# A change to a kernel

A Trainium2 kernel in Tile. Each change is traced through the code before it is run; then its result is given, and at the end why.

## The inputs

From the reference program:

~~~python
D_MODEL = 1024
BATCH = 1
SEQ = 256
DEPTH = 2
CHUNK = 64
Q_BLOCK = 128
EPS = 1e-6
ROPE_THETA = 10000.0
A_HEADS = D_MODEL // 128
A_DK = 64
A_DV = 64
B_HEADS = D_MODEL // 128
B_DH = 64
C_DH = 64
C_DV = 2 * C_DH
C_HEADS = D_MODEL // C_DV
N_GROUPS = 4
EXPERTS_PER_GROUP = 8
TOP_K_IN_GROUP = 2
D_EXPERT = D_MODEL // 2
N_EVEN = (DEPTH + 1) // 2
N_ODD = DEPTH // 2
_EVEN_COLS = (A_HEADS * A_DK, A_HEADS * A_DK, A_HEADS * A_DV, A_HEADS * A_DV,
              B_HEADS * B_DH, B_HEADS * B_DH, B_HEADS * B_DH, B_HEADS)
EVEN_IN = sum(_EVEN_COLS)
EVEN_SPLITS = tuple(int(c) for c in np.cumsum(_EVEN_COLS)[:-1])
EVEN_OUT = A_HEADS * A_DV + B_HEADS * B_DH
ODD_IN = C_HEADS * (2 * C_DH + 2 * C_DH + C_DV)
ODD_OUT = C_HEADS * C_DV
kernel_name = 'hybrid_hgrn2_fox_diffattn_hmoe'
~~~

The reference program's inputs, by name, type and shape:

~~~text
x: float32 [1, 256, 1024]
positions: int32 [1, 256]
hgrn_lb_logits: float32 [2, 512]
norm_mix: float32 [2, 1024]
norm_ffn: float32 [2, 1024]
even_w_in: float32 [1, 1024, 3592]
even_w_out: float32 [1, 1024, 1024]
fox_f_bias: float32 [1, 8]
hgrn_out_norm: float32 [1, 64]
fox_q_norm: float32 [1, 64]
fox_k_norm: float32 [1, 64]
odd_w_in: float32 [1, 1024, 3072]
odd_w_out: float32 [1, 1024, 1024]
diff_q_norm: float32 [1, 64]
diff_k_norm: float32 [1, 64]
diff_lambda_q1: float32 [1, 64]
diff_lambda_k1: float32 [1, 64]
diff_lambda_q2: float32 [1, 64]
diff_lambda_k2: float32 [1, 64]
diff_subln: float32 [1, 128]
moe_router_group: float32 [2, 1024, 4]
moe_router_expert: float32 [2, 4, 1024, 8]
moe_w_gate: float32 [2, 4, 8, 1024, 512]
moe_w_up: float32 [2, 4, 8, 1024, 512]
moe_w_down: float32 [2, 4, 8, 512, 1024]
~~~

## The kernel

This version passes the check below.

~~~python
import math
from contextlib import ExitStack
import concourse.bass as bass
import concourse.tile as tile
from concourse import mybir
from concourse._compat import with_exitstack
F32 = mybir.dt.float32
BF16 = mybir.dt.bfloat16
I32 = mybir.dt.int32
AF = mybir.ActivationFunctionType
ALU = mybir.AluOpType
AX = mybir.AxisListType
PSUM = bass.MemoryType.PSUM
P = 128
D = 1024
S = 256
NT = S // P
KD = D // P
FE = 512
NE = 32
CAP = 32
NEXTRA = 16
EPS = 1e-6
NEG = -1e30
LAMBDA_INIT = 0.8 - 0.6 * math.exp(-0.3)
C_ID, C_TRI, C_CM, C_LVL, C_SEL, C_IOTA = 0, 128, 256, 384, 576, 640
C_P4, C_P8, C_HP, C_KM, C_INV, C_EPS, C_ONE = 896, 900, 908, 910, 912, 944, 945
C_N = 946
def _pi2():
    out, rest = [], 2.0 * math.pi
    for bits in (6.28125,):
        out.append(bits)
        rest -= bits
    for q in (2.0 ** -17, 2.0 ** -27):
        c = math.floor(rest / q) * q
        out.append(c)
        rest -= c
    return out + [rest]
PI2 = _pi2()
V_GM, V_GF, V_LB, V_HG, V_SUB, V_LAM, V_FB = 0, 16, 32, 40, 41, 42, 46
V_FQ, V_FK, V_DQ, V_DK, V_N = 54, 118, 182, 246, 310
@with_exitstack
def hybrid_kernel(ctx: ExitStack, tc: tile.TileContext, x, pos, vec, wr, wbf, const,
                  w_in0, w_out0, w_in1, w_out1, w_gate, w_up, w_down, out, cap=CAP, nring=7):
    nc = tc.nc
    cst = ctx.enter_context(tc.tile_pool(name="cst", bufs=1))
    ring = ctx.enter_context(tc.tile_pool(name="ring", bufs=nring))
    sc = ctx.enter_context(tc.tile_pool(name="sc", bufs=2))
    ps = ctx.enter_context(tc.tile_pool(name="ps", bufs=2, space=PSUM))
    n_small = [0]
    def s4(shape, dt=F32):
        return sc.tile(shape, dt, name="s4", tag="s4", bufs=15)
    def s2(shape, dt=F32):
        return sc.tile(shape, dt, name="s2", tag="s2", bufs=6)
    def sm(shape, dt=F32):
        n_small[0] += 1
        return sc.tile(shape, dt, name=f"sm{n_small[0]}", tag="sm", bufs=16)
    def pa(shape):
        return ps.tile(shape, F32, name="pa", tag="pa", bufs=2)
    def pb(shape):
        return ps.tile(shape, F32, name="pb", tag="pb", bufs=2)
    def pc(shape):
        return ps.tile(shape, F32, name="pc", tag="pc", bufs=2)
    V, A, G, T = nc.vector, nc.scalar, nc.gpsimd, nc.tensor
    h = cst.tile([P, NT, D], F32, name="h")
    for t in range(NT):
        nc.sync.dma_start(out=h[:, t, :], in_=x[t * P:(t + 1) * P, :])
    ct = cst.tile([P, C_N], F32, name="ct")
    nc.scalar.dma_start(out=ct, in_=const)
    vt = cst.tile([P, V_N], F32, name="vt")
    nc.scalar.dma_start(out=vt, in_=vec)
    posi = cst.tile([P, NT], I32, name="posi")
    nc.scalar.dma_start(out=posi, in_=pos)
    wbt = cst.tile([P, KD, 8], F32, name="wbt")
    nc.scalar.dma_start(out=wbt, in_=wbf)
    wrt = cst.tile([P, 2, KD, 36], F32, name="wrt")
    nc.scalar.dma_start(out=wrt, in_=wr)
    ident = ct[:, C_ID:C_ID + P]
    tri = ct[:, C_TRI:C_TRI + P]
    cmask = ct[:, C_CM:C_CM + P]
    sel = ct[:, C_SEL:C_SEL + 64]
    eps = ct[:, C_EPS:C_EPS + 1]
    one = ct[:, C_ONE:C_ONE + 1]
    hpc = ct[:, C_HP:C_HP + 2]
    chunks = []
    def cols(w, n):
        v = w.rearrange("(p k) f -> p k f", k=KD)
        return [(v[:, :, 512 * j:512 * j + 512], KD) for j in n]
    def rows(w):
        v = w.rearrange("(k p) c -> p k c", p=P)
        return [(v[:, 4 * j:4 * j + 4, :], 4) for j in range(2)]
    gate_v = w_gate.rearrange("l g e (p k) f -> (l g e) p k f", k=KD)
    up_v = w_up.rearrange("l g e (p k) f -> (l g e) p k f", k=KD)
    down_v = w_down.rearrange("l g e (p k) f -> (l g e) p k f", k=4)
    def experts(l):
        r = []
        for e in range(NE):
            r += [(gate_v[l * NE + e], KD), (up_v[l * NE + e], KD), (down_v[l * NE + e], 4)]
        return r
    chunks += cols(w_in0, (1, 0, 3, 2, 4, 5, 6)) + rows(w_out0) + experts(0)
    chunks += cols(w_in1, (0, 2, 4, 1, 3, 5)) + rows(w_out1) + experts(1)
    issued = []
    taken = [0]
    def issue():
        if len(issued) < len(chunks):
            src, k = chunks[len(issued)]
            w = ring.tile([P, k, 4096 // k], F32, name="w", tag="w")
            nc.sync.dma_start(out=w, in_=src)
            issued.append(w)
    def take():
        w = issued[taken[0]]
        taken[0] += 1
        return w
    for _ in range(nring):
        issue()
    def rstd_of(dst, ssq, n):
        A.activation(out=dst, in_=ssq, func=AF.Ln, scale=1.0 / n, bias=eps)
        A.activation(out=dst, in_=dst, func=AF.Exp, scale=-0.5)
    def norm_perm():
        us = []
        for t in range(NT):
            junk = s4([P, D])
            ss = sm([P, 1])
            A.activation(out=junk, in_=h[:, t, :], func=AF.Square, accum_out=ss)
            rs = sm([P, 1])
            rstd_of(rs, ss, D)
            u = s4([P, KD, P])
            V.tensor_scalar(out=u, in0=h[:, t, :].rearrange("a (p k) -> a k p", k=KD), scalar1=rs, scalar2=None,
                            op0=ALU.mult)
            us.append(u)
        return us
    def to_uT(us, gain):
        uT = [s4([P, 4, S]) for _ in range(2)]
        for t in range(NT):
            for kh in range(2):
                pt = pb([P, 4, P])
                for k in range(4):
                    T.transpose(out=pt[:, k, :], in_=us[t][:, 4 * kh + k, :], identity=ident)
                V.tensor_tensor(out=uT[kh][:, :, t * P:(t + 1) * P], in0=pt,
                                in1=gain[:, 4 * kh:4 * kh + 4].unsqueeze(2).broadcast_to([P, 4, P]), op=ALU.mult)
        return lambda k, a=0, b=S: uT[k // 4][:, k % 4, a:b]
    def proj_tok(uT, w, t):
        pt = pa([P, 512])
        for k in range(KD):
            T.matmul(out=pt, lhsT=uT(k, t * P, (t + 1) * P), rhs=w[:, k, :], start=k == 0, stop=k == KD - 1)
        return pt
    def proj_T(uT, w, m2):
        pt = pa([P, 2, S])
        for m in range(2):
            c = (2 * m2 + m) * P
            for k in range(KD):
                T.matmul(out=pt[:, m, :], lhsT=w[:, k, c:c + P], rhs=uT(k), start=k == 0, stop=k == KD - 1)
        return pt
    def head_norm(pt):
        pv = pt.rearrange("p (n d) -> p n d", d=64)
        sq = s2([P, 8, 64])
        A.activation(out=sq, in_=pv, func=AF.Square)
        ss = sm([P, 8])
        V.tensor_reduce(out=ss, in_=sq, axis=AX.X, op=ALU.add)
        rs = sm([P, 8])
        rstd_of(rs, ss, 64)
        qn = s2([P, 8, 64])
        V.tensor_tensor(out=qn, in0=pv, in1=rs.unsqueeze(2).broadcast_to([P, 8, 64]), op=ALU.mult)
        return qn
    def transpose_heads(qn, dst, m0, t):
        pt = pb([P, 4, P])
        q2 = qn.rearrange("p n d -> p (n d)")
        for m in range(4):
            T.transpose(out=pt[:, m, :], in_=q2[:, m * P:(m + 1) * P], identity=ident)
        A.copy(out=dst[:, m0:m0 + 4, t * P:(t + 1) * P], in_=pt)
    def scores(qT, kT, m, bias0, bias1):
        pt = pc([P, 2, 512])
        for hp in range(2):
            r = slice(64 * hp, 64 * hp + 64)
            T.matmul(out=pt[:, hp, 0:P], lhsT=qT[r, m, 0:P], rhs=kT[r, m, 0:P], start=True, stop=True)
            T.matmul(out=pt[:, hp, P:P + S], lhsT=qT[r, m, P:S], rhs=kT[r, m, 0:S], start=True, stop=True)
        L = s4([P, 2, 384])
        mx = sm([P, 4])
        for hp in range(2):
            for t in range(NT):
                c = slice(0, P) if t == 0 else slice(P, P + S)
                i = 2 * hp + t
                V.tensor_tensor_reduce(out=L[:, hp, c], in0=pt[:, hp, c], in1=(bias0, bias1)[t](hp), scale=1.0,
                                       scalar=-3e38, op0=ALU.add, op1=ALU.max, accum_out=mx[:, i:i + 1])
        nm = sm([P, 4])
        V.tensor_scalar(out=nm, in0=mx, scalar1=-1.0, scalar2=None, op0=ALU.mult)
        sums = sm([P, 4])
        for hp in range(2):
            for t in range(NT):
                c = slice(0, P) if t == 0 else slice(P, P + S)
                i = 2 * hp + t
                A.activation(out=L[:, hp, c], in_=L[:, hp, c], func=AF.Exp, bias=nm[:, i:i + 1], scale=1.0,
                             accum_out=sums[:, i:i + 1])
        rc = sm([P, 4])
        V.reciprocal(out=rc, in_=sums)
        return L, rc
    def p_transposed(probs):
        pt = pc([P, 2, 512])
        for i, pr in enumerate(probs):
            for b in range(3):
                T.transpose(out=pt[:, i, b * P:(b + 1) * P], in_=pr[:, b * P:(b + 1) * P], identity=ident)
        PT = s4([P, 2, 384])
        A.copy(out=PT[:, 0, :], in_=pt[:, 0, 0:384])
        V.tensor_copy(out=PT[:, 1, :], in_=pt[:, 1, 0:384])
        return PT
    def apply_probs(ot, v0, v1, p0, p1):
        T.matmul(out=ot[:, 0:P], lhsT=v0, rhs=p0[:, 0:P], start=True, stop=True)
        T.matmul(out=ot[:, P:S], lhsT=v0, rhs=p0[:, P:S], start=True, stop=False)
        T.matmul(out=ot[:, P:S], lhsT=v1, rhs=p1, start=False, stop=True)
    def add_out(oT):
        acc = [pc([P, 2, 512]) for _ in range(NT)]
        for k in range(8):
            if k % 4 == 0:
                w = take()
            for t in range(NT):
                for n in range(2):
                    T.matmul(out=acc[t][:, n, :], lhsT=oT(k, t * P, (t + 1) * P),
                             rhs=w[:, k % 4, n * 512:(n + 1) * 512], start=k == 0, stop=k == 7)
            if k % 4 == 3:
                issue()
        for t in range(NT):
            V.tensor_tensor(out=h[:, t, :], in0=h[:, t, :], in1=acc[t].rearrange("p n c -> p (n c)"), op=ALU.add)
    def even():
        us = norm_perm()
        uT = to_uT(us, vt[:, V_GM:V_GM + 8])
        lb = sm([P, 4])
        oml = sm([P, 4])
        m_ = sm([P, 4])
        e2 = sm([P, 2, 4])
        lbl = vt[:, V_LB:V_LB + 8].rearrange("p (r m) -> p r m", r=2)
        V.tensor_tensor(out=m_, in0=lbl[:, 0, :], in1=lbl[:, 1, :], op=ALU.max)
        V.tensor_tensor(out=e2, in0=lbl, in1=m_.unsqueeze(1).broadcast_to([P, 2, 4]), op=ALU.subtract)
        A.activation(out=e2, in_=e2, func=AF.Exp)
        V.tensor_tensor(out=m_, in0=e2[:, 0, :], in1=e2[:, 1, :], op=ALU.add)
        V.reciprocal(out=m_, in_=m_)
        V.tensor_tensor(out=lb, in0=e2[:, 0, :], in1=m_, op=ALU.mult)
        V.tensor_scalar(out=oml, in0=lb, scalar1=-1.0, scalar2=1.0, op0=ALU.mult, op1=ALU.add)
        f = s4([P, 4, S])
        B = s4([P, 4, S])
        q = s4([P, 4, S])
        Aq = s4([P, 4, S])
        Ts = s4([P, 1024])
        flat = lambda a: a.rearrange("p m t -> p (m t)")
        w = take()
        for m2 in range(2):
            pt = proj_T(uT, w, m2)
            for m in range(2):
                mm = 2 * m2 + m
                A.activation(out=f[:, mm, :], in_=pt[:, m, :], func=AF.Sigmoid)
                V.tensor_scalar(out=f[:, mm, :], in0=f[:, mm, :], scalar1=oml[:, mm:mm + 1], scalar2=lb[:, mm:mm + 1],
                                op0=ALU.mult, op1=ALU.add)
                V.tensor_scalar(out=B[:, mm, :], in0=f[:, mm, :], scalar1=-1.0, scalar2=1.0, op0=ALU.mult, op1=ALU.add)
        issue()
        w = take()
        for m2 in range(2):
            pt = proj_T(uT, w, m2)
            c = slice(2 * m2, 2 * m2 + 2)
            A.activation(out=q[:, c, :], in_=pt, func=AF.Sigmoid)
            V.tensor_tensor(out=q[:, c, :], in0=q[:, c, :], in1=pt, op=ALU.mult)
            V.tensor_tensor(out=Aq[:, c, :], in0=q[:, c, :], in1=f[:, c, :], op=ALU.mult)
        issue()
        D32 = s2([P, 2, 8, 32])
        ST0 = s4([P, 4, S])
        ST0b = s4([P, 4, S])
        STh = [ST0, ST0b]
        ST1 = s4([P, 2, 4, P])
        G.memset(D32, 0.0)
        G.memset(ST0, 0.0)
        G.memset(ST0b, 0.0)
        G.memset(ST1, 0.0)
        Tcur = [flat(f)]
        Toff = [0]
        def diag_level(i, lhs, rhs):
            pt = pc([P, 2, 512])
            for m in range(4):
                for t in range(NT):
                    for b in range(4):
                        c = slice(t * P + 32 * b, t * P + 32 * b + 32)
                        for hp in range(2):
                            r = slice(64 * hp, 64 * hp + 64)
                            T.matmul(out=pt[32 * b:32 * b + 32, hp, (2 * m + t) * 32:(2 * m + t) * 32 + 32],
                                     lhsT=lhs[r, m, c], rhs=rhs[r, m, c], start=True, stop=True,
                                     tile_position=(64 * hp, 32 * b))
            mask = ct[:, C_LVL + 32 * i:C_LVL + 32 * i + 32].bitcast(I32)
            for hp in range(2):
                V.copy_predicated(out=D32[:, hp, :, :], mask=mask.unsqueeze(1).broadcast_to([P, 8, 32]),
                                  data=pt[:, hp, 0:256].rearrange("p (x t) -> p x t", t=32))
        def double(hh):
            x_ = 1024 // (2 * hh)
            av = flat(Aq).rearrange("p (x two r) -> p x two r", two=2, r=hh)
            bv = flat(B).rearrange("p (x two r) -> p x two r", two=2, r=hh)
            tv = Tcur[0].rearrange("p (x two) -> p x two", two=2)
            V.tensor_tensor(out=av[:, :, 1, :], in0=av[:, :, 1, :], in1=tv[:, :, 0:1].broadcast_to([P, x_, hh]),
                            op=ALU.mult)
            V.tensor_tensor(out=bv[:, :, 0, :], in0=bv[:, :, 0, :], in1=tv[:, :, 1:2].broadcast_to([P, x_, hh]),
                            op=ALU.mult)
            nt = Ts[:, Toff[0]:Toff[0] + x_]
            Toff[0] += x_
            V.tensor_tensor(out=nt, in0=tv[:, :, 0], in1=tv[:, :, 1], op=ALU.mult)
            Tcur[0] = nt
        def level32():
            pt = pc([P, 2, 512])
            for m in range(4):
                for t in range(NT):
                    for c2 in range(2):
                        c = t * P + 64 * c2
                        for hp in range(2):
                            r = slice(64 * hp, 64 * hp + 64)
                            T.matmul(out=pt[64 * c2:64 * c2 + 32, hp, (2 * m + t) * 32:(2 * m + t) * 32 + 32],
                                     lhsT=B[r, m, c:c + 32], rhs=Aq[r, m, c + 32:c + 64], start=True, stop=True,
                                     tile_position=(64 * hp, 64 * c2))
            for hp in range(2):
                for c2 in range(2):
                    r = slice(64 * c2, 64 * c2 + 32)
                    src = pt[r, hp, 0:256].rearrange("p (m t x) -> p m t x", m=4, t=2)
                    A.copy(out=STh[hp][r, :, 64 * c2 + 32:64 * c2 + 64], in_=src[:, :, 0, :])
                    A.copy(out=ST1[r, hp, :, 64 * c2 + 32:64 * c2 + 64], in_=src[:, :, 1, :])
        def level64():
            pt = pc([P, 2, 512])
            for m in range(4):
                for t in range(NT):
                    c = t * P
                    for hp in range(2):
                        r = slice(64 * hp, 64 * hp + 64)
                        T.matmul(out=pt[0:64, hp, (2 * m + t) * 64:(2 * m + t) * 64 + 64],
                                 lhsT=B[r, m, c:c + 64], rhs=Aq[r, m, c + 64:c + P], start=True, stop=True,
                                 tile_position=(64 * hp, 0))
            for hp in range(2):
                src = pt[0:64, hp, :].rearrange("p (m t x) -> p m t x", m=4, t=2)
                A.copy(out=STh[hp][0:64, :, 64:P], in_=src[:, :, 0, :])
                A.copy(out=ST1[0:64, hp, :, 64:P], in_=src[:, :, 1, :])
        def level128():
            pt = pc([P, 2, 512])
            for m in range(4):
                for hp in range(2):
                    r = slice(64 * hp, 64 * hp + 64)
                    T.matmul(out=pt[:, hp, m * P:(m + 1) * P], lhsT=B[r, m, 0:P], rhs=Aq[r, m, P:S],
                             start=True, stop=True)
            for hp in range(2):
                A.copy(out=STh[hp][:, :, P:S], in_=pt[:, hp, :].rearrange("p (m x) -> p m x", m=4))
        def diag_out():
            for hp in range(2):
                for b in range(4):
                    r = slice(32 * b, 32 * b + 32)
                    src = D32[r, hp, :, :].rearrange("p (m t) x -> p m t x", t=2)
                    G.tensor_copy(out=STh[hp][r, :, 32 * b:32 * b + 32], in_=src[:, :, 0, :])
                    G.tensor_copy(out=ST1[r, hp, :, 32 * b:32 * b + 32], in_=src[:, :, 1, :])
        steps = [lambda: (diag_level(0, B, q), diag_level(1, B, Aq), double(1)),
                 lambda: (diag_level(2, B, Aq), double(2)),
                 lambda: (diag_level(3, B, Aq), double(4)),
                 lambda: (diag_level(4, B, Aq), double(8)),
                 lambda: (diag_level(5, B, Aq), double(16)),
                 lambda: (level32(), double(32)),
                 lambda: (level64(), double(64)),
                 lambda: (level128(), diag_out())]
        g = s4([P, 4, S])
        w = take()
        for m2 in range(2):
            pt = proj_T(uT, w, m2)
            c = slice(2 * m2, 2 * m2 + 2)
            A.activation(out=g[:, c, :], in_=pt, func=AF.Sigmoid)
            V.tensor_tensor(out=g[:, c, :], in0=g[:, c, :], in1=pt, op=ALU.mult)
        issue()
        steps.pop(0)()
        w = take()
        va = s4([P, NT, 512])
        for t in range(NT):
            pt = proj_tok(uT, w, t)
            A.copy(out=va[:, t, :], in_=pt)
        issue()
        steps.pop(0)()
        lf = sm([P, NT, 8])
        pf = pb([P, NT, 8])
        for t in range(NT):
            for k in range(KD):
                T.matmul(out=pf[:, t, :], lhsT=uT(k, t * P, (t + 1) * P), rhs=wbt[:, k, :], start=k == 0,
                         stop=k == KD - 1)
        z = sm([P, NT, 8])
        az = sm([P, NT, 8])
        V.tensor_tensor(out=z, in0=pf, in1=vt[:, V_FB:V_FB + 8].unsqueeze(1).broadcast_to([P, NT, 8]), op=ALU.add)
        V.tensor_scalar(out=az, in0=z, scalar1=-1.0, scalar2=None, op0=ALU.mult)
        V.tensor_tensor(out=az, in0=az, in1=z, op=ALU.min)
        A.activation(out=az, in_=az, func=AF.Exp)
        A.activation(out=az, in_=az, func=AF.Ln, bias=one)
        V.tensor_scalar(out=z, in0=z, scalar1=0.0, scalar2=None, op0=ALU.min)
        V.tensor_tensor(out=lf, in0=az, in1=z, op=ALU.subtract)
        gq = sm([P, 64])
        V.tensor_scalar(out=gq, in0=vt[:, V_FQ:V_FQ + 64], scalar1=0.125, scalar2=None, op0=ALU.mult)
        qT = s4([P, 4, S])
        kT = s4([P, 4, S])
        vb = s4([P, NT, 512])
        late = []
        for w_i, (grow, dst) in enumerate(((gq, qT), (vt[:, V_FK:V_FK + 64], kT))):
            w = take()
            for t in range(NT):
                pt = proj_tok(uT, w, t)
                qn = head_norm(pt)
                G.tensor_tensor(out=qn, in0=qn, in1=grow.unsqueeze(1).broadcast_to([P, 8, 64]), op=ALU.mult)
                late.append(lambda qn=qn, dst=dst, t=t: transpose_heads(qn, dst, 0, t))
                steps.pop(0)()
                if len(late) > 1:
                    late.pop(0)()
            issue()
        w = take()
        for t in range(NT):
            pt = proj_tok(uT, w, t)
            A.copy(out=vb[:, t, :], in_=pt)
            if late:
                late.pop(0)()
            steps.pop(0)()
        issue()
        pcum = pb([8, S])
        T.matmul(out=pcum[:, 0:P], lhsT=lf[:, 0, :], rhs=tri, start=True, stop=True)
        T.matmul(out=pcum[:, P:S], lhsT=lf[:, 0, :], rhs=one.broadcast_to([P, P]), start=True, stop=False)
        T.matmul(out=pcum[:, P:S], lhsT=lf[:, 1, :], rhs=tri, start=False, stop=True)
        ncum = s2([8, S])
        V.tensor_copy(out=ncum, in_=pcum)
        CB0 = s4([P, 8, P])
        CB1 = [s4([P, 4, S]) for _ in range(2)]
        for m2 in range(4):
            pt = pb([P, 2, S])
            for i in range(2):
                hd = 2 * m2 + i
                T.matmul(out=pt[:, i, :], lhsT=ct[0:8, C_ID + hd:C_ID + hd + 1].broadcast_to([8, P]), rhs=ncum,
                         start=True, stop=True)
            hs = slice(2 * m2, 2 * m2 + 2)
            cm = cmask.unsqueeze(1).broadcast_to([P, 2, P])
            dst = CB1[m2 // 2][:, 2 * (m2 % 2):2 * (m2 % 2) + 2, :]
            V.tensor_tensor(out=CB0[:, hs, :], in0=pt[:, :, 0:P], in1=cm, op=ALU.add)
            A.copy(out=dst[:, :, 0:P], in_=pt[:, :, 0:P])
            V.tensor_tensor(out=dst[:, :, P:S], in0=pt[:, :, P:S], in1=cm, op=ALU.add)
        oa = s4([P, 4, S])
        ob = s4([P, 4, S])
        hg = vt[:, V_HG:V_HG + 1]
        def blockones():
            bo = s2([P, 2, 64])
            V.tensor_copy(out=bo[0:64], in_=hpc[0:64].unsqueeze(2).broadcast_to([64, 2, 64]))
            V.tensor_copy(out=bo[64:P], in_=hpc[64:P].unsqueeze(2).broadcast_to([64, 2, 64]))
            return bo.rearrange("p a b -> p (a b)")
        bo = blockones()
        def hgrn_pair(m):
            ot = pb([P, S])
            for hp in range(2):
                r = slice(64 * hp, 64 * hp + 64)
                c = slice((2 * m + hp) * 64, (2 * m + hp) * 64 + 64)
                apply_probs(ot[r], va[:, 0, c], va[:, 1, c], STh[hp][:, m, :], ST1[:, hp, m, :])
            sq = s2([P, S])
            A.activation(out=sq, in_=ot, func=AF.Square)
            V.scalar_tensor_tensor(out=oa[:, m, :], in0=ot, scalar=hg, in1=g[:, m, :], op0=ALU.mult, op1=ALU.mult)
            return sq
        def hgrn_norm(m, sq):
            pn = pb([P, S])
            T.matmul(out=pn, lhsT=bo, rhs=sq, start=True, stop=True)
            rs = s2([P, S])
            rstd_of(rs, pn, 64)
            V.tensor_tensor(out=oa[:, m, :], in0=oa[:, m, :], in1=rs, op=ALU.mult)
        def fox_soft(m):
            L, rc = scores(qT, kT, m, lambda hp: CB0[:, 2 * m + hp, :],
                           lambda hp: CB1[m // 2][:, 2 * (m % 2) + hp, :])
            for hp in range(2):
                for t in range(NT):
                    c = slice(0, P) if t == 0 else slice(P, P + S)
                    i = 2 * hp + t
                    V.tensor_scalar(out=L[:, hp, c], in0=L[:, hp, c], scalar1=rc[:, i:i + 1], scalar2=None,
                                    op0=ALU.mult)
            return L
        def fox_out(m, PT):
            ot = pb([P, S])
            for hp in range(2):
                r = slice(64 * hp, 64 * hp + 64)
                c = slice((2 * m + hp) * 64, (2 * m + hp) * 64 + 64)
                apply_probs(ot[r], vb[:, 0, c], vb[:, 1, c], PT[:, hp, 0:S], PT[:, hp, S:384])
            A.copy(out=ob[:, m, :], in_=ot)
        sqs, Ls, PTs = {}, {}, {}
        for i in range(7):
            if i < 4:
                Ls[i] = fox_soft(i)
                sqs[i] = hgrn_pair(i)
            if 0 <= i - 1 < 4:
                hgrn_norm(i - 1, sqs.pop(i - 1))
                L = Ls.pop(i - 1)
                PTs[i - 1] = p_transposed([L[:, 0, :], L[:, 1, :]])
            if 0 <= i - 2 < 4:
                fox_out(i - 2, PTs.pop(i - 2))
        add_out(lambda k, a, b: (oa, ob)[k // 4][:, k % 4, a:b])
    def odd():
        us = norm_perm()
        uT = to_uT(us, vt[:, V_GM + 8:V_GM + 16])
        lamv = vt[0:64, V_LAM:V_LAM + 4].rearrange("p (a b) -> p a b", b=2)
        pr = sm([64, 2])
        V.tensor_tensor(out=pr, in0=lamv[:, :, 0], in1=lamv[:, :, 1], op=ALU.mult)
        pl = pb([P, 2])
        T.matmul(out=pl, lhsT=ct[0:64, C_ONE:C_ONE + 1].broadcast_to([64, P]), rhs=pr, start=True, stop=True)
        el = sm([P, 2])
        A.activation(out=el, in_=pl, func=AF.Exp)
        nlam = sm([P, 1])
        V.tensor_scalar(out=nlam, in0=el[:, 1:2], scalar1=el[:, 0:1], scalar2=-LAMBDA_INIT, op0=ALU.subtract,
                        op1=ALU.add)
        posf = sm([P, NT])
        V.tensor_copy(out=posf, in_=posi)
        ang = sm([P, NT, 32])
        V.tensor_tensor(out=ang, in0=ct[:, C_INV:C_INV + 32].unsqueeze(1).broadcast_to([P, NT, 32]),
                        in1=posf.unsqueeze(2).broadcast_to([P, NT, 32]), op=ALU.mult)
        turns = sm([P, NT, 32])
        V.tensor_scalar(out=turns, in0=ang, scalar1=1.0 / (2.0 * math.pi), scalar2=None, op0=ALU.mult)
        V.tensor_scalar(out=turns, in0=turns, scalar1=12582912.0, scalar2=None, op0=ALU.add)
        V.tensor_scalar(out=turns, in0=turns, scalar1=12582912.0, scalar2=None, op0=ALU.subtract)
        for c in PI2:
            V.scalar_tensor_tensor(out=ang, in0=turns, scalar=-c, in1=ang, op0=ALU.mult, op1=ALU.add)
        V.tensor_scalar(out=ang, in0=ang, scalar1=3.141592, scalar2=-3.141592, op0=ALU.min, op1=ALU.max)
        sin = sm([P, NT, 32])
        cos = sm([P, NT, 32])
        A.activation(out=sin, in_=ang, func=AF.Sin)
        A.activation(out=cos, in_=ang, func=AF.Sin, scale=0.5)
        V.tensor_tensor(out=cos, in0=cos, in1=cos, op=ALU.mult)
        V.tensor_scalar(out=cos, in0=cos, scalar1=-2.0, scalar2=1.0, op0=ALU.mult, op1=ALU.add)
        tabs = []
        misc = s4([P, 1024])
        for off, sc_ in ((V_DQ, 0.125), (V_DK, 1.0)):
            gr = vt[:, off:off + 64]
            if sc_ != 1.0:
                gs = sm([P, 64])
                V.tensor_scalar(out=gs, in0=gr, scalar1=sc_, scalar2=None, op0=ALU.mult)
                gr = gs
            gv = gr.rearrange("p (a b) -> p a b", a=2).unsqueeze(1).broadcast_to([P, NT, 2, 32])
            cg, sg = (misc[:, 256 * len(tabs) + 128 * i:256 * len(tabs) + 128 * i + 128].rearrange(
                "p (t a d) -> p t a d", t=NT, a=2) for i in range(2))
            G.tensor_tensor(out=cg, in0=gv, in1=cos.unsqueeze(2).broadcast_to([P, NT, 2, 32]), op=ALU.mult)
            G.tensor_tensor(out=sg, in0=gv, in1=sin.unsqueeze(2).broadcast_to([P, NT, 2, 32]), op=ALU.mult)
            tabs.append((cg, sg))
        subl = sm([P, 1])
        V.tensor_scalar(out=subl, in0=vt[:, V_SUB:V_SUB + 1], scalar1=1.0 - LAMBDA_INIT, scalar2=None, op0=ALU.mult)
        bias0 = ct[:, C_KM:C_KM + 2].unsqueeze(2).broadcast_to([P, 2, 64])
        km = misc[:, 512:896].rearrange("p (a b) -> p a b", a=3)
        V.memset(km[:, 1, :], 0.0)
        V.tensor_copy(out=km[:, 0, :].rearrange("p (a b) -> p a b", a=2), in_=bias0)
        V.tensor_copy(out=km[:, 2, :].rearrange("p (a b) -> p a b", a=2), in_=bias0)
        kmf = km.rearrange("p a b -> p (a b)")
        qT = [s4([P, 4, S]) for _ in range(2)]
        kT = [s4([P, 4, S]) for _ in range(2)]
        vv = [s4([P, NT, 512]) for _ in range(2)]
        oT = [s4([P, 4, S]) for _ in range(2)]
        def rope(pt, tab, t):
            qn = head_norm(pt)
            cg, sg = tab
            a = s2([P, 8, 2, 32])
            b = s2([P, 8, 2, 32])
            q4 = qn.rearrange("p n (a d) -> p n a d", a=2)
            qf = qn.rearrange("p n d -> p n d")
            cgt = cg[:, t].rearrange("p a d -> p (a d)").unsqueeze(1).broadcast_to([P, 8, 64])
            sgt = sg[:, t].rearrange("p a d -> p (a d)").unsqueeze(1).broadcast_to([P, 8, 64])
            V.tensor_tensor(out=a.rearrange("p n a d -> p n (a d)"), in0=qf, in1=cgt, op=ALU.mult)
            G.tensor_tensor(out=b.rearrange("p n a d -> p n (a d)"), in0=qf, in1=sgt, op=ALU.mult)
            V.tensor_tensor(out=q4[:, :, 0, :], in0=a[:, :, 0, :], in1=b[:, :, 1, :], op=ALU.subtract)
            G.tensor_tensor(out=q4[:, :, 1, :], in0=a[:, :, 1, :], in1=b[:, :, 0, :], op=ALU.add)
            return qn
        def soft(hd):
            L, rc = scores(qT[hd // 4], kT[hd // 4], hd % 4, lambda hp: kmf[:, 0:P], lambda hp: kmf[:, P:384])
            V.tensor_scalar(out=rc[:, 2:4], in0=rc[:, 2:4], scalar1=nlam, scalar2=None, op0=ALU.mult)
            for t in range(NT):
                c = slice(0, P) if t == 0 else slice(P, P + S)
                G.tensor_scalar(out=L[:, 1, c], in0=L[:, 1, c], scalar1=rc[:, 2 + t:3 + t], scalar2=None,
                                op0=ALU.mult)
                V.scalar_tensor_tensor(out=L[:, 0, c], in0=L[:, 0, c], scalar=rc[:, t:t + 1], in1=L[:, 1, c],
                                       op0=ALU.mult, op1=ALU.add)
            return L
        def head_out(hd, PT, i):
            ot = pb([P, S])
            c = slice((hd % 4) * P, (hd % 4) * P + P)
            v = vv[hd // 4]
            apply_probs(ot, v[:, 0, c], v[:, 1, c], PT[:, i, 0:S], PT[:, i, S:384])
            sq = s2([P, S])
            A.activation(out=sq, in_=ot, func=AF.Square)
            V.tensor_scalar(out=oT[hd // 4][:, hd % 4, :], in0=ot, scalar1=subl, scalar2=None, op0=ALU.mult)
            return sq
        def head_fin(hd, sq):
            pn = pb([P, S])
            T.matmul(out=pn, lhsT=onesm, rhs=sq, start=True, stop=True)
            rs = s2([P, S])
            rstd_of(rs, pn, P)
            o = oT[hd // 4][:, hd % 4, :]
            V.tensor_tensor(out=o, in0=o, in1=rs, op=ALU.mult)
        onesm = misc[:, 896:1024]
        V.memset(onesm, 1.0)
        pending = []
        Ls, PTs, sqs = {}, {}, {}
        def stage(i):
            if i < 4:
                Ls[i] = [soft(2 * i), soft(2 * i + 1)]
            if 0 <= i - 1 < 4:
                PTs[i - 1] = p_transposed([L[:, 0, :] for L in Ls.pop(i - 1)])
            if 0 <= i - 2 < 4:
                PT = PTs.pop(i - 2)
                for j in range(2):
                    hd = 2 * (i - 2) + j
                    head_fin(hd, head_out(hd, PT, j))
        late = []
        for half in range(2):
            for what in range(3):
                w = take()
                for t in range(NT):
                    pt = proj_tok(uT, w, t)
                    if what < 2:
                        qn = rope(pt, tabs[what], t)
                        dst = (qT, kT)[what][half]
                        late.append(lambda qn=qn, dst=dst, t=t: transpose_heads(qn, dst, 0, t))
                    else:
                        A.copy(out=vv[half][:, t, :], in_=pt)
                    if len(late) > 1 or (what == 2 and late):
                        late.pop(0)()
                    if half == 1 and t == 1 and what < 2:
                        stage(what)
                issue()
        for i in range(2, 6):
            stage(i)
        add_out(lambda k, a, b: oT[k // 4][:, k % 4, a:b])
    def moe(l):
        us = norm_perm()
        gain = vt[:, V_GF + 8 * l:V_GF + 8 * l + 8]
        uT = to_uT(us, gain)
        lg = s2([P, NT, 36])
        pl = pa([P, NT, 36])
        for t in range(NT):
            for k in range(KD):
                T.matmul(out=pl[:, t, :], lhsT=uT(k, t * P, (t + 1) * P), rhs=wrt[:, l, k, :], start=k == 0,
                         stop=k == KD - 1)
        V.tensor_copy(out=lg, in_=pl)
        gl = lg[:, :, 0:4]
        b4 = lambda a: a.unsqueeze(2).broadcast_to([P, NT, 4])
        b8 = lambda a: a.unsqueeze(2).broadcast_to([P, NT, 8])
        p4 = ct[:, C_P4:C_P4 + 4].unsqueeze(1).broadcast_to([P, NT, 4])
        p8 = ct[:, C_P8:C_P8 + 8].unsqueeze(1).broadcast_to([P, NT, 8])
        def first_max(src, prio, bb, n):
            m = sm([P, NT])
            V.tensor_reduce(out=m, in_=src, axis=AX.X, op=ALU.max)
            oh = sm([P, NT, n])
            V.tensor_tensor(out=oh, in0=src, in1=bb(m), op=ALU.is_equal)
            V.tensor_tensor(out=oh, in0=oh, in1=prio, op=ALU.mult)
            r = sm([P, NT])
            V.tensor_reduce(out=r, in_=oh, axis=AX.X, op=ALU.max)
            V.tensor_tensor(out=oh, in0=oh, in1=bb(r), op=ALU.is_equal)
            return m, oh
        gm, goh = first_max(gl, p4, b4, 4)
        ge = sm([P, NT, 4])
        V.tensor_tensor(out=ge, in0=gl, in1=b4(gm), op=ALU.subtract)
        A.activation(out=ge, in_=ge, func=AF.Exp)
        pg = sm([P, NT])
        V.tensor_reduce(out=pg, in_=ge, axis=AX.X, op=ALU.add)
        V.reciprocal(out=pg, in_=pg)
        ml = sm([P, NT, 4, 8])
        gohb = goh.unsqueeze(3).broadcast_to([P, NT, 4, 8])
        V.tensor_tensor(out=ml, in0=lg[:, :, 4:36].rearrange("p t (g e) -> p t g e", g=4), in1=gohb, op=ALU.mult)
        sl = sm([P, NT, 8])
        V.tensor_reduce(out=sl, in_=ml.rearrange("p t g e -> p t e g"), axis=AX.X, op=ALU.add)
        smx = sm([P, NT])
        V.tensor_reduce(out=smx, in_=sl, axis=AX.X, op=ALU.max)
        V.tensor_tensor(out=sl, in0=sl, in1=b8(smx), op=ALU.subtract)
        A.activation(out=sl, in_=sl, func=AF.Exp)
        v1, o1 = first_max(sl, p8, b8, 8)
        V.tensor_tensor(out=sl, in0=sl, in1=o1, op=ALU.subtract)
        v2, o2 = first_max(sl, p8, b8, 8)
        sw = sm([P, NT])
        V.tensor_tensor(out=sw, in0=v1, in1=v2, op=ALU.add)
        V.reciprocal(out=sw, in_=sw)
        V.tensor_tensor(out=sw, in0=sw, in1=pg, op=ALU.mult)
        V.tensor_tensor(out=v1, in0=v1, in1=sw, op=ALU.mult)
        V.tensor_tensor(out=v2, in0=v2, in1=sw, op=ALU.mult)
        a8 = sm([P, NT, 8])
        V.tensor_tensor(out=a8, in0=o1, in1=o2, op=ALU.add)
        V.tensor_tensor(out=o1, in0=o1, in1=b8(v1), op=ALU.mult)
        V.tensor_tensor(out=o2, in0=o2, in1=b8(v2), op=ALU.mult)
        V.tensor_tensor(out=o1, in0=o1, in1=o2, op=ALU.add)
        CW = sm([P, NT, 4, 8])
        A_ = sm([P, NT, 4, 8])
        V.tensor_tensor(out=A_, in0=gohb, in1=a8.unsqueeze(2).broadcast_to([P, NT, 4, 8]), op=ALU.mult)
        V.tensor_tensor(out=CW, in0=gohb, in1=o1.unsqueeze(2).broadcast_to([P, NT, 4, 8]), op=ALU.mult)
        Av = A_.rearrange("p t g e -> p t (g e)")
        CWv = CW.rearrange("p t g e -> p t (g e)")
        pr = pb([P, NT, NE])
        T.matmul(out=pr[:, 0, :], lhsT=tri, rhs=Av[:, 0, :], start=True, stop=True)
        T.matmul(out=pr[:, 1, :], lhsT=one.broadcast_to([P, P]), rhs=Av[:, 0, :], start=True, stop=False)
        T.matmul(out=pr[:, 1, :], lhsT=tri, rhs=Av[:, 1, :], start=False, stop=True)
        RA = sm([P, NT, NE])
        V.tensor_tensor(out=RA, in0=pr, in1=Av, op=ALU.mult)
        OH = [s4([P, NE, 32]) for _ in range(NT)]
        for t in range(NT):
            V.tensor_tensor(out=OH[t], in0=RA[:, t, :].unsqueeze(2).broadcast_to([P, NE, 32]),
                            in1=ct[:, C_IOTA:C_IOTA + 32].unsqueeze(1).broadcast_to([P, NE, 32]), op=ALU.is_equal)
        gb = gain.unsqueeze(2)
        def gather(qd):
            xg = s4([P, KD, P])
            for kh in range(2):
                pt = pb([P, 4, P])
                for k in range(4):
                    for t in range(NT):
                        T.matmul(out=pt[:, k, :], lhsT=us[t][:, 4 * kh + k, :], rhs=OH[t][:, 4 * qd:4 * qd + 4, :],
                                 start=t == 0, stop=t == NT - 1)
                V.tensor_tensor(out=xg[:, 4 * kh:4 * kh + 4, :], in0=pt,
                                in1=gb[:, 4 * kh:4 * kh + 4].broadcast_to([P, 4, P]), op=ALU.mult)
            Sm = s2([P, S])
            pt = pb([P, S])
            for t in range(NT):
                ow = s2([P, 4, 32])
                G.tensor_tensor(out=ow, in0=OH[t][:, 4 * qd:4 * qd + 4, :],
                                in1=CWv[:, t, 4 * qd:4 * qd + 4].unsqueeze(2).broadcast_to([P, 4, 32]), op=ALU.mult)
                T.transpose(out=pt[:, t * P:(t + 1) * P], in_=ow.rearrange("p e s -> p (e s)"), identity=ident)
            A.copy(out=Sm, in_=pt)
            return xg, Sm
        def hidden(gp):
            gs = s2([P, 4, P])
            A.copy(out=gs, in_=gp.rearrange("p (f k) -> p k f", k=4))
            tp = pb([P, 4, 64])
            for k in range(4):
                T.matmul(out=tp[:, k, :], lhsT=gs[:, k, :], rhs=sel, start=True, stop=True)
            hid = sc.tile([P, 4, 32], F32, name="hid", tag="hid", bufs=2)
            A.activation(out=hid, in_=tp[:, :, 0:32], func=AF.Silu)
            V.tensor_tensor(out=hid, in0=hid, in1=tp[:, :, 32:64], op=ALU.mult)
            return hid
        y = [pc([P, 2, 512]) for _ in range(NT)]
        cur = gather(0)
        for qd in range(8):
            xg, Sm = cur
            ys = s4([P, D])
            for es in range(4):
                wx = (issued[taken[0]], issued[taken[0] + 1])
                gp = pa([P, 512])
                for kk in range(4):
                    for j in range(4):
                        k = 4 * (j % 2) + kk
                        T.matmul(out=gp[32 * j:32 * j + 32, :], lhsT=xg[:, k, 32 * es:32 * es + 32],
                                 rhs=wx[j // 2][:, k, :], start=kk == 0, stop=kk == 3, tile_position=(0, 32 * j))
                take(), take()
                issue(), issue()
                hid = hidden(gp)
                wd = take()
                dp = pa([P, 256])
                for k in range(4):
                    for j in range(4):
                        T.matmul(out=dp[32 * j:32 * j + 32, :], lhsT=hid[:, k, :], rhs=wd[:, k, 256 * j:256 * j + 256],
                                 start=k == 0, stop=k == 3, tile_position=(0, 32 * j))
                issue()
                for j in range(4):
                    (V.tensor_copy if j % 2 else A.copy)(out=ys[32 * es:32 * es + 32, 256 * j:256 * j + 256],
                                                         in_=dp[32 * j:32 * j + 32, :])
                if es == 2 and qd < 7:
                    cur = gather(qd + 1)
            for t in range(NT):
                for n in range(2):
                    T.matmul(out=y[t][:, n, :], lhsT=Sm[:, t * P:(t + 1) * P], rhs=ys[:, n * 512:(n + 1) * 512],
                             start=qd == 0, stop=qd == 7)
        for t in range(NT):
            for n in range(2):
                c = slice(n * 512, (n + 1) * 512)
                V.tensor_tensor(out=h[:, t, c], in0=h[:, t, c], in1=y[t][:, n, :], op=ALU.add)
                if l == 1:
                    nc.sync.dma_start(out=out[t * P:(t + 1) * P, c], in_=h[:, t, c])
    stages = (even, lambda: moe(0), odd, lambda: moe(1))
    for st in stages:
        st()
def _consts():
    import numpy as np
    c = np.zeros((P, C_N), np.float32)
    i = np.arange(P)
    c[:, C_ID:C_ID + P] = np.eye(P)
    c[:, C_TRI:C_TRI + P] = i[:, None] <= i[None, :]
    c[:, C_CM:C_CM + P] = np.where(i[None, :] <= i[:, None], 0.0, NEG)
    s, t = i % 32, np.arange(32)
    c[:, C_LVL:C_LVL + 32] = s[:, None] == t[None, :]
    for n, hh in enumerate((1, 2, 4, 8, 16)):
        m = ((s[:, None] // (2 * hh) == t[None, :] // (2 * hh)) & (s[:, None] // hh % 2 == 0)
             & (t[None, :] // hh % 2 == 1))
        c[:, C_LVL + 32 * (n + 1):C_LVL + 32 * (n + 2)] = m
    j = np.arange(64)
    c[:, C_SEL:C_SEL + 64] = (i[:, None] // 64 == j[None, :] // 32) & (i[:, None] % 32 == j[None, :] % 32)
    c[:, C_IOTA:C_IOTA + 256] = 1 + np.arange(256)
    c[:, C_P4:C_P4 + 4] = (4, 3, 2, 1)
    c[:, C_P8:C_P8 + 8] = (8, 7, 6, 5, 4, 3, 2, 1)
    c[:64, C_HP] = 1
    c[64:, C_HP + 1] = 1
    c[:64, C_KM + 1] = NEG
    c[:, C_INV:C_INV + 32] = (10000.0 ** (-np.arange(32) / 32)).astype(np.float32)
    c[:, C_EPS] = EPS
    c[:, C_ONE] = 1
    return c
def _layout(inp):
    import numpy as np
    g = lambda n: np.asarray(inp[n])
    v = np.zeros((P, V_N), np.float32)
    for l in range(2):
        v[:, V_GM + 8 * l:V_GM + 8 * l + 8] = g("norm_mix")[l].reshape(P, KD)
        v[:, V_GF + 8 * l:V_GF + 8 * l + 8] = g("norm_ffn")[l].reshape(P, KD)
    v[:, V_LB:V_LB + 8] = g("hgrn_lb_logits").reshape(2, 4, P).transpose(2, 0, 1).reshape(P, 8)
    v[:, V_HG] = np.tile(g("hgrn_out_norm")[0], 2)
    v[:, V_SUB] = g("diff_subln")[0]
    for n, name in enumerate(("q1", "k1", "q2", "k2")):
        v[:64, V_LAM + n] = g("diff_lambda_" + name)[0]
    v[:, V_FB:V_FB + 8] = g("fox_f_bias")[0]
    v[:, V_FQ:V_FQ + 64] = g("fox_q_norm")[0]
    v[:, V_FK:V_FK + 64] = g("fox_k_norm")[0]
    v[:, V_DQ:V_DQ + 64] = g("diff_q_norm")[0]
    v[:, V_DK:V_DK + 64] = g("diff_k_norm")[0]
    wr = np.concatenate([g("moe_router_group"), g("moe_router_expert").transpose(0, 2, 1, 3).reshape(2, D, NE)], 2)
    w0 = g("even_w_in")[0]
    arrays = {
        "x": g("x")[0],
        "pos": g("positions")[0].reshape(NT, P).T,
        "vec": v,
        "wr": wr.reshape(2, P, KD, 36).transpose(1, 0, 2, 3),
        "wbf": w0[:, 3584:3592].reshape(P, KD, 8),
        "const": _consts(),
        "w_in0": w0, "w_out0": g("even_w_out")[0], "w_in1": g("odd_w_in")[0], "w_out1": g("odd_w_out")[0],
        "w_gate": g("moe_w_gate"), "w_up": g("moe_w_up"), "w_down": g("moe_w_down"),
    }
    return {k: np.ascontiguousarray(a) for k, a in arrays.items()}
def kernel(**inputs):
    import concourse.bacc as bacc
    import numpy as np
    from concourse.bass_utils import run_bass_kernel_spmd
    nc = bacc.Bacc("TRN2", target_bir_lowering=False, num_devices=1)
    arrays = _layout(inputs)
    args = [nc.dram_tensor(k, a.shape, mybir.dt.from_np(a.dtype), kind="ExternalInput").ap()
            for k, a in arrays.items()]
    out = nc.dram_tensor("out", (S, D), F32, kind="ExternalOutput").ap()
    with tile.TileContext(nc) as tc:
        hybrid_kernel(tc, *args, out)
    r = run_bass_kernel_spmd(nc, [arrays], core_ids=[0])
    return np.asarray(r.results[0]["out"]).reshape(1, S, D)
~~~

## The check

Each version is built for the chip and then run in the instruction-level simulator with its race detector on. The run must end, and the outputs must be finite and agree with the reference within bounds. A version can fail by a data race, a semaphore race, a deadlock, NaN or inf, wrong values, a read of memory that it has not written, or a refusal by the build. The simulator fills memory that was never written with NaN and refuses most reads of bytes that still belong to an earlier tile. Tile gives a tile its slot at its first write; tiles of one tag take their slots in the order in which the code first writes them, while other ready work may be reordered; a deadlock over slots is found when the kernel is built.

## Change 1, to the kernel above

~~~diff
--- before.py
+++ after.py
@@ -41,7 +41,7 @@
 V_FQ, V_FK, V_DQ, V_DK, V_N = 54, 118, 182, 246, 310
 @with_exitstack
 def hybrid_kernel(ctx: ExitStack, tc: tile.TileContext, x, pos, vec, wr, wbf, const,
-                  w_in0, w_out0, w_in1, w_out1, w_gate, w_up, w_down, out, cap=CAP, nring=7):
+                  w_in0, w_out0, w_in1, w_out1, w_gate, w_up, w_down, out, nring=7):
     nc = tc.nc
     cst = ctx.enter_context(tc.tile_pool(name="cst", bufs=1))
     ring = ctx.enter_context(tc.tile_pool(name="ring", bufs=nring))
@@ -686,6 +686,33 @@
         for t in range(NT):
             V.tensor_tensor(out=OH[t], in0=RA[:, t, :].unsqueeze(2).broadcast_to([P, NE, 32]),
                             in1=ct[:, C_IOTA:C_IOTA + 32].unsqueeze(1).broadcast_to([P, NE, 32]), op=ALU.is_equal)
+        pn = pb([NE, 2])
+        for t in range(NT):
+            T.matmul(out=pn[:, 0:1], lhsT=Av[:, t, :], rhs=one, start=t == 0, stop=t == NT - 1)
+        cnt = sm([NE, 1])
+        V.tensor_copy(out=cnt, in_=pn[:, 0:1])
+        more = sm([NE, S // CAP])
+        V.tensor_scalar(out=more, in0=ct[0:NE, C_IOTA + CAP - 1:C_IOTA + S:CAP], scalar1=cnt, scalar2=None,
+                        op0=ALU.is_lt)
+        xe = sm([NE, 1])
+        V.tensor_reduce(out=xe, in_=more, axis=AX.X, op=ALU.add)
+        T.matmul(out=pn[:, 1:2], lhsT=tri[0:NE, 0:NE], rhs=xe, start=True, stop=True)
+        cs = sm([NE, 1])
+        V.tensor_copy(out=cs, in_=pn[:, 1:2])
+        past = sm([NE, NEXTRA])
+        V.tensor_scalar(out=past, in0=ct[0:NE, C_IOTA:C_IOTA + NEXTRA], scalar1=cs, scalar2=None, op0=ALU.is_gt)
+        px = pb([1, 64])
+        T.matmul(out=px[:, 0:NEXTRA], lhsT=ct[0:NE, C_ONE:C_ONE + 1], rhs=past, start=True, stop=True)
+        T.matmul(out=px[:, NEXTRA:2 * NEXTRA], lhsT=xe, rhs=past, start=True, stop=True)
+        T.matmul(out=px[:, 2 * NEXTRA:2 * NEXTRA + 1], lhsT=ct[0:NE, C_ONE:C_ONE + 1], rhs=xe, start=True, stop=True)
+        tabf = sm([1, 2 * NEXTRA + 1])
+        V.tensor_copy(out=tabf, in_=px[:, 0:2 * NEXTRA + 1])
+        V.tensor_tensor(out=tabf[:, NEXTRA:2 * NEXTRA], in0=ct[0:1, C_IOTA:C_IOTA + NEXTRA],
+                        in1=tabf[:, NEXTRA:2 * NEXTRA], op=ALU.subtract)
+        V.tensor_scalar(out=tabf[:, NEXTRA:2 * NEXTRA], in0=tabf[:, NEXTRA:2 * NEXTRA], scalar1=float(CAP),
+                        scalar2=None, op0=ALU.mult)
+        tab = sm([1, 2 * NEXTRA + 1], I32)
+        V.tensor_copy(out=tab, in_=tabf)
         gb = gain.unsqueeze(2)
         def gather(qd):
             xg = s4([P, KD, P])
@@ -716,9 +743,66 @@
             A.activation(out=hid, in_=tp[:, :, 0:32], func=AF.Silu)
             V.tensor_tensor(out=hid, in0=hid, in1=tp[:, :, 32:64], op=ALU.mult)
             return hid
+        def extra(iv):
+            e = nc.values_load(tab[:, bass.ds(iv, 1)], min_val=0, max_val=NE - 1)
+            off = nc.values_load(tab[:, bass.ds(iv + NEXTRA, 1)], min_val=0, max_val=S - CAP)
+            xg = s4([P, KD, 32])
+            pt = pb([P, KD, 32])
+            oh = s2([P, NT, 32])
+            for t in range(NT):
+                V.tensor_tensor(out=oh[:, t, :], in0=RA[:, t, bass.ds(e, 1)].broadcast_to([P, 32]),
+                                in1=ct[:, bass.ds(off + C_IOTA, 32)], op=ALU.is_equal)
+            for k in range(KD):
+                for t in range(NT):
+                    T.matmul(out=pt[:, k, :], lhsT=us[t][:, k, :], rhs=oh[:, t, :], start=t == 0, stop=t == NT - 1)
+            V.tensor_tensor(out=xg, in0=pt, in1=gb.broadcast_to([P, KD, 32]), op=ALU.mult)
+            pt = pb([32, S])
+            Sm = s2([32, S])
+            for t in range(NT):
+                V.tensor_tensor(out=oh[:, t, :], in0=oh[:, t, :], in1=CWv[:, t, bass.ds(e, 1)].broadcast_to([P, 32]),
+                                op=ALU.mult)
+                T.transpose(out=pt[:, t * P:(t + 1) * P], in_=oh[:, t, :], identity=ident)
+            A.copy(out=Sm, in_=pt)
+            gp = pa([P, 512])
+            for x_, wx in enumerate((w_gate, w_up)):
+                wv = wx.rearrange("l g e d f -> (l g e d) f")[bass.ds(e * D + l * NE * D, D), :]
+                wv = wv.rearrange("(p k) f -> p k f", k=KD)
+                for k2 in range(4):
+                    w = s4([P, 2, 512])
+                    nc.sync.dma_start(out=w, in_=wv[:, 2 * k2:2 * k2 + 2, :])
+                    for i in range(2):
+                        k = 2 * k2 + i
+                        j = 2 * x_ + k // 4
+                        T.matmul(out=gp[32 * j:32 * j + 32, :], lhsT=xg[:, k, :], rhs=w[:, i, :], start=k % 4 == 0,
+                                 stop=k % 4 == 3, tile_position=(0, 32 * j))
+            hid = hidden(gp)
+            wv = w_down.rearrange("l g e d f -> (l g e d) f")[bass.ds(e * FE + l * NE * FE, FE), :]
+            wv = wv.rearrange("(p k) f -> p k f", k=4)
+            dp = pa([P, 256])
+            for k in range(4):
+                w = s4([P, D])
+                nc.sync.dma_start(out=w, in_=wv[:, k, :])
+                for j in range(4):
+                    T.matmul(out=dp[32 * j:32 * j + 32, :], lhsT=hid[:, k, :], rhs=w[:, 256 * j:256 * j + 256],
+                             start=k == 0, stop=k == 3, tile_position=(0, 32 * j))
+            ys = s4([32, D])
+            for j in range(4):
+                V.tensor_copy(out=ys[:, 256 * j:256 * j + 256], in_=dp[32 * j:32 * j + 32, :])
+            for t in range(NT):
+                for n in range(2):
+                    po = pb([P, 512])
+                    T.matmul(out=po, lhsT=Sm[:, t * P:(t + 1) * P], rhs=ys[:, n * 512:(n + 1) * 512], start=True,
+                             stop=True)
+                    V.tensor_tensor(out=h[:, t, n * 512:(n + 1) * 512], in0=h[:, t, n * 512:(n + 1) * 512], in1=po,
+                                    op=ALU.add)
         y = [pc([P, 2, 512]) for _ in range(NT)]
         cur = gather(0)
         for qd in range(8):
+            if qd == 4:
+                n_extra = nc.values_load(tab[:, 2 * NEXTRA:2 * NEXTRA + 1], min_val=0, max_val=NEXTRA)
+                with tc.If(n_extra > 0):
+                    with tc.For_i(0, n_extra, 1) as iv:
+                        extra(iv)
             xg, Sm = cur
             ys = s4([P, D])
             for es in range(4):
~~~

### Trace

1. Hunks in order.
 - Signature: `cap=CAP` is dropped.
 - After `OH`: one pb tile `pn` [32,2], sm tiles `cnt`, `more`, `xe`, `cs`, `past`, one pb tile `px` [1,64], then sm tiles `tabf` and `tab` (I32).
 - `extra(iv)`: register loads from `tab`; s4 tiles `xg`, twelve `w`, `ys`; s2 tiles `oh`, `Sm`, and `gs` through `hidden`; one `hid` tile; two pa tiles; pb tiles `pt` twice, `tp`, and `po` four times; sync DMAs from DRAM at register offsets; adds into `h`.
 - Main loop at `qd == 4`: load of `n_extra`, `tc.If`, and a `For_i` around `extra`.

2. Is `cap` still read? The body never names it, and `kernel` calls `hybrid_kernel(tc, *args, out)`. `CAP` is a module constant equal to 32, so the new lines resolve.

3. Counts. `pn[:, 0:1]` takes `lhsT=Av[:, t, :]` [128,32] and `rhs=one` [128,1], with start at t=0 and stop at t=1. The output is [32,1], one count per expert. `more` reads columns 671, 703, ..., 895. That is 8 columns, equal to `S // CAP`, and they hold 32, 64, ..., 256. With cnt=33 only 32 < 33, so xe=1. With cnt=32, xe=0. With cnt=256, xe=7. Input, pointer scalar and output all start at partition 0, so the start quadrants agree.

4. Does the second start in `pn` damage the first column? The Trainium skill's PSUM page says `first_mm` clears bits over the bank and quadrant and leaves data alone. Column 0 is also finished, and copied to `cnt`, before `xe` can exist. The matmul at column 1 needs `xe`, so the data chain orders TensorE behind VectorE there. `px` holds three closed single-matmul groups in columns 0:16, 16:32 and 32:33. Nothing accumulates onto an earlier one, and all 33 columns that `tabf` copies are written.

5. Table values. `tri[i,j]` is i<=j, so `cs` is the inclusive prefix sum of `xe`. Take xe=2 for expert 5 and 1 for expert 9. Then cs is 0 for experts 0-4, 2 for 5-8, and 3 from 9 on. Trip 0 has iota 1: `past` is true for experts 0-4, sum 5, consumed 0, offset (1-0)*32=32. Trip 1 has iota 2: sum 5, offset 64. Trip 2 has iota 3: experts 0-8 are past, sum 9, consumed 2, offset 32. `n_extra` is 3, so later table entries, where e would be 32, are never loaded by the loop. Could `n_extra` pass 16? Assignments total 256*2=512, and each extra needs 32 before it, so the sum stays at or below 16. The offset reaches at most 7*32=224, equal to `S - CAP`. The slice `off + C_IOTA` then ends at 640+224+32=896, inside `ct`. The small integers convert exactly to I32.

6. Slots of sm (16). During this code the tiles with later readers are `CW`, `A_`, `RA`, the new short chain and `tab`. The chain adds at most `cnt`, `more`, `xe`, `cs`, `past`, `tabf`, `tab`. That makes ten at once even if none of the seven is released, so no cycle. The readers of `RA`, `CW` and `tab` inside the block come before any later sm tile, which first appears in the next stage's `norm_perm`.

7. Slots of s4 (15). At the block, `us` holds 2, `OH` 2, and the xg of `gather(4)` 1. Ten remain. `extra` writes xg, then 12 weight tiles, each read at once by matmuls on the queue, then `ys`. Eight gate and up tiles plus xg make nine; the down tiles reuse slots released by earlier matmuls. None of those matmuls waits on a later s4 tile. For s2 (6): the `Sm` of `gather(4)`, `oh`, the new `Sm` and `gs` make 4.

8. PSUM. Tags pa, pb and pc take 2+2+4=8 banks, unchanged. pb order before the block is `pr`, `pn`, `px`, then the tiles of `gather(0)`. `pr` ends with `RA`, so `pn` and `px` can follow. In `extra` the order is gather `pt`, transpose `pt`, `tp`, `po` x4, each evacuated before its second successor needs the slot. Does `extra` disturb the open sums in `y`? They live in pc and no pc tile is written in `extra`. A start in pa or pb clears only its own bank, so `y` stays intact until qd=7.

9. Arithmetic of `extra`. `oh` compares `RA` column e with off+1..off+32, the next ranks after the main path's 1..32. The gather matmuls give [128,32] per k in a tile of 1024 bytes, one bank, with k's pair of matmuls closed before k+1 starts. `oh` is then multiplied in place by `CWv` after the gather matmuls read it; those are tracked accesses of one tile. Its transpose fills all 32x256 of `pt`.

10. Expert matmuls. `j = 2 * x_ + k // 4` covers j=0,1 for gate and 2,3 for up; start falls at k=0 and 4, stop at k=3 and 7. Each j is its own 32-partition quadrant, so a start at j=1 leaves j=0's bits. All 128 rows are written before `hidden` reads them. Row base `e * D + l * NE * D` with `(p k)` matches `gate_v`; the down base with k=4 matches `down_v` and the `(f k)` split in `hidden`. At e=31, l=1 the down slice ends at 64*512, the exact row total.

11. `ys` [32,1024]: the four copies read `dp` at partitions 32j and write partition 0. Each has one tensor input, so the two-SBUF-input quadrant rule is not reached. `po` is [128,512] fp32, one bank, with K=32 from both operands at partition 0. Adding to `h` here and again after qd=7 is safe: the norm has already produced `us`, both adds run on VectorE as tracked accesses, and the output DMA comes after the last.

12. Space in bytes per partition: cst about 8192+3784+1240+8+256+2304=15784, ring 114688, s4 61440, s2 12288, sm 4096, hid 1024. The sum is 209320 against about 208 KiB. It is near the limit, so growth matters: new s4 tiles are at most 4096, s2 at most 2048, sm at most 256. No tag maximum grows.

13. Control flow. Do prefetched ring weights cross the loop badly? Their DMAs depend only on readers emitted before the block, and no ring tile is issued in `extra`. The xg and `Sm` of `gather(4)` are written before the block and read after it. If `n_extra` is 0 the body is skipped, and no tile first written inside is read outside. The loop's semaphores are generated and its back edge drains. The code of `values_load` and of a register slice followed by `rearrange` is not printed; the Trainium skill does not say how they lower. All bounds given are consistent.

14. Forecast: no fault emerges. The riskiest new access is the register-indexed weight and rank read inside a loop placed amid the open `y` sums. It is closed by the `tab` bounds of step 5 and by `extra` using only pa and pb banks. The remaining risk is a build refusal over the dynamic slices or the nested loop.

Verdict before the run: it passes the check (chance of passing: 83 in 100).

### Result

The version deadlocked.

~~~text
DeadlockException: Deadlock detected!
Tile s4_2534 (needed by I-2493, BassTileConditionalBlock from kernel.py::803) is waiting for a slot of tag 's4' (without tag= or offset=, a tile's tag is its name) of pool 'sc' (bufs=15); only 5 of that tag's slots are held (by s4_1300, s4_1308, s4_1415, s4_1416, s4_2391), but this control-flow block can't start until as many are free as its body uses.
Tile w_2666 (needed by I-2667, InstDMACopy from kernel.py::108) is waiting for a slot of tag 'w' (without tag= or offset=, a tile's tag is its name) of pool 'ring' (bufs=7); all of that tag's slots are held by w_2331, w_2354, w_2356, w_2385, w_2438, w_2440, w_2469.
If the tiles on a line above must be live at the same time, raise bufs= for their tag or give some of them another tag.
  line 908, in kernel: with tile.TileContext(nc) as tc:
~~~

## Trying a fix

The first line says that the control-flow block needing `s4_2534` cannot start until tag `s4` has as many free slots as its body uses. Five of 15 are held: two `us`, two `OH` and the xg of `gather(4)`, all read after it, so ten are free. `extra` names one xg, eight gate and up `w`, four down `w` and one `ys`: fourteen. The added `w = s4(...)` lines inside the loops set this off; step 7 counted on reuse inside the body. The second line likely follows: readers of the seven held ring tiles wait behind the block, so `w_2666` gets no slot. The body must need at most ten. Raising `bufs` by the missing four costs 16384 bytes against about 3,500 left, so four weight tiles, rewritten, serve all three matrices.

~~~diff
--- before.py
+++ after.py
@@ -765,9 +765,10 @@
             A.copy(out=Sm, in_=pt)
             gp = pa([P, 512])
+            ws = [s4([P, 2, 512]) for _ in range(4)]
             for x_, wx in enumerate((w_gate, w_up)):
                 wv = wx.rearrange("l g e d f -> (l g e d) f")[bass.ds(e * D + l * NE * D, D), :]
                 wv = wv.rearrange("(p k) f -> p k f", k=KD)
                 for k2 in range(4):
-                    w = s4([P, 2, 512])
+                    w = ws[k2]
                     nc.sync.dma_start(out=w, in_=wv[:, 2 * k2:2 * k2 + 2, :])
                     for i in range(2):
@@ -781,5 +782,5 @@
             dp = pa([P, 256])
             for k in range(4):
-                w = s4([P, D])
+                w = ws[k].rearrange("p i f -> p (i f)")
                 nc.sync.dma_start(out=w, in_=wv[:, k, :])
                 for j in range(4):
~~~

The body now names six `s4` tiles: xg, four weights and `ys`, against ten free, so the block can start. Each rewrite of a weight tile waits for the matmuls that read it, as tracked accesses, and no tag grows in size. The other tags should fit: three `s2` tiles, two `pa`, one `hid`, and two `pb` slots already evacuated. A hidden fault in the dynamic slices or the nested loop remains the main risk. Chance of passing: 80 in 100.

The patched version passed the check.

The run confirms that the block starts once its body names six `s4` tiles, and it passed the check in the simulator, not on a chip. The patch cures the fault for the check and keeps the change whole. At most four weight tiles of `extra` can be in flight. Reuse for gate and up alone would leave 1+4+4+1 = 10 tiles, likely enough, so the need for the down hunk is not proven.

## Why change 1 failed

The deciding rule is in the message: a control-flow block is entered only when its body's need fits beside the tiles held across it. The demand itself is not printed; it looks capped at `bufs`, since seven `pb` tiles of `extra` pass with `bufs=2`. Before the change there was no such block: the Python loops unroll, so each tile got its slot at its own first write.

On a chip. The build stops while the instructions are being ordered, so no program exists and nothing reaches a chip.

The trace in hindsight. Step 7 went wrong. It had both numbers, ten free slots and twelve weight tiles beside `xg` and `ys`, yet wrote "the down tiles reuse slots released by earlier matmuls". That assumed it is enough that slots inside the block are obtained one by one, as in straight-line code. `with tc.If(n_extra > 0):` and the `For_i` make the body one unit in the schedule, so its need has to be met at entry. The comparison of 14 with 10 was open from the printed code.

Step 13 asked about semaphores, skipped bodies and ring DMAs, but not about slots at the block's entry. Step 14's forecast that no fault emerges was false, since it rested on step 7. It placed the remaining risk in dynamic slices and the nested loop's build; the patched version keeps both and passed. The space sum of step 12 recounts correctly at 209320, but bytes decided only against more `bufs`.

To carry over. When a change puts tile allocations inside a `tc.If` or `For_i` block, a cautious count per tag is the tiles the body creates, taking at most `bufs` (the cap inferred above), against `bufs` less the tiles live across the block; do not count on slots freed within the body to bring the need below that.
